# A change to a kernel

A Trainium2 kernel in raw Bass. Each change is traced through the code before it is run; then its result is given, and at the end why.

## The inputs

From the reference program:

~~~python
D_MODEL = 1024
BATCH = 1
SEQ = 2048
DEPTH = 1
DEC_BATCH = 8
DEC_SEQ = 1
PAST_LEN = 4096
PAGE_SIZE = 128
HEAD_DIM = 64
Q_BLOCK = 128
EPS = 1e-6
NEG_INF = -1e30
SCALE = HEAD_DIM ** -0.5
F32 = jnp.float32
A_WINDOWS = (128, 512, 2048)
A_DILATIONS = (1, 4, 16)
A_HPG = 2
A_HEADS = A_HPG * len(A_WINDOWS)
A_WIDTH = A_HEADS * HEAD_DIM
B_HEADS = 4
B_WIDTH = B_HEADS * HEAD_DIM
FGATE_BIAS0 = 8.0
C_HEADS = 6
C_INNER = C_HEADS * HEAD_DIM
C_GROUPS = 2
C_STATE = 128
C_CONV = 4
C_CONV_DIM = C_INNER + 2 * C_GROUPS * C_STATE
C_CHUNK = 128
MIX_WIDTH = A_WIDTH + B_WIDTH + C_INNER
D_FF = 2816
FFN_CONV = 3
REL_BUCKETS = 32
REL_MAX_DIST = 2048
IN_SIZES = (A_WIDTH, A_WIDTH, A_WIDTH, B_WIDTH, B_WIDTH, B_WIDTH, B_HEADS, C_INNER, C_CONV_DIM, C_HEADS)
IN_COLS = sum(IN_SIZES)
IN_SPLITS = tuple(int(s) for s in np.cumsum(IN_SIZES)[:-1])
kernel_name = "hybrid_dilated_fox_ssd_decoder_step"
~~~

The reference program's inputs, by name, type and shape:

~~~text
x_prompt: float32 [1, 2048, 1024]
x_sample: float32 [8, 1, 1024]
cache_win0: float32 [1, 8, 128, 2, 2, 64]
cache_win1: float32 [1, 8, 512, 2, 2, 64]
cache_win2: float32 [1, 8, 2048, 2, 2, 64]
cache_fox_kv: float32 [1, 320, 128, 2, 4, 64]
cache_fox_logf: float32 [1, 320, 128, 4]
state_ssm: float32 [1, 8, 6, 64, 128]
state_ssm_conv: float32 [1, 8, 3, 896]
state_ffn_conv: float32 [1, 8, 2, 2816]
page_table: int32 [8, 32]
rel_bias: float32 [32, 6]
ln_mix_w: float32 [1, 1024]
w_in: float32 [1, 1024, 3210]
fox_fgate_b: float32 [1, 4]
ssm_conv_w: float32 [1, 4, 896]
ssm_conv_b: float32 [1, 896]
ssm_dt_bias: float32 [1, 6]
ssm_A_log: float32 [1, 6]
ssm_D: float32 [1, 6]
ssm_norm_w: float32 [1, 384]
w_out: float32 [1, 1024, 1024]
ln_ffn_w: float32 [1, 1024]
w_up: float32 [1, 1024, 5632]
ffn_conv_w: float32 [1, 3, 2816]
ffn_conv_b: float32 [1, 2816]
w_down: float32 [1, 2816, 1024]
final_norm_w: float32 [1024]
~~~

## The kernel

This version passes the check below. Parts that the changes do not touch are left out, as marked.

~~~python
from contextlib import ExitStack, contextmanager
import numpy as np
import concourse.bass as bass
from concourse import mybir
F32 = mybir.dt.float32
F32R = mybir.dt.float32r
BF16 = mybir.dt.bfloat16
I32 = mybir.dt.int32
ALU = mybir.AluOpType
ACT = mybir.ActivationFunctionType
AX = mybir.AxisListType
P = 128
D_MODEL = 1024
KT = D_MODEL // P
SEQ = 2048
DEC = 8
TILES = SEQ // P
# ... lines 18 to 32 left out
C_INNER = C_HEADS * HD
C_GROUPS = 2
C_STATE = 128
C_CONV = 4
CONV_DIM = C_INNER + 2 * C_GROUPS * C_STATE
D_FF = 2816
FF_TILES = D_FF // P
FFN_CONV = 3
# ... lines 41 to 48 left out
class Steps:
    def __init__(self, sem):
        self.sem, self.base, self.n = sem, 0, 0
    def mark(self, ins, by=1):
        ins.then_inc(self.sem, by)
        self.n += by
    def link(self, eng, ins):
        self.mark(ins)
        eng.wait_ge(self.sem, self.base + self.n)
    @contextmanager
    def loop(self, i, trips, per_trip):
        base = self.base + self.n
        self.base, self.n = i * per_trip + base, 0
        yield
        assert self.n == per_trip, (self.n, per_trip)
        self.base, self.n = base + trips * per_trip, 0
# ... lines 65 to 76 left out
def project(nc, tag, w_d, xT_d, x_d, lnw_d, out_d, widths, rstd_all, first, beside=None):
# ... lines 78 to 80 left out
    with ExitStack() as ctx:
        def sb(name, shape, dt=F32):
            return ctx.enter_context(nc.sbuf_tensor(f"{tag}_{name}", shape, dt))
        def sem(name):
            return ctx.enter_context(nc.semaphore(f"{tag}_{name}"))
# ... lines 86 to 89 left out
        xT = sb("xT", [P, 2, KT, P])
# ... lines 91 to 110 left out
        dve = Steps(sem("dve"))
# ... lines 112 to 119 left out
        def _(sp):
            sp.dma_start(lnw[:], lnw_d).then_inc(lnw_landed, 16)
            def load(t, slot, use):
# ... lines 123 to 126 left out
                sp.dma_start(xT[:, slot], xT_d[bass.ds(t, 1)].rearrange("a p k n -> (a p) k n")
# ... lines 128 to 170 left out
        def _(v):
            def split_h(t, slot, use):
# ... lines 173 to 175 left out
                dve.link(v, v.tensor_tensor(hs[:], xT[:, slot], lnw[:].unsqueeze(2).to_broadcast([P, KT, P]),
# ... lines 177 to 180 left out
            def norm(t, slot):
                if first:
                    v.wait_ge(squared, t + 1)
                    dve.link(v, v.tensor_scalar(ssq[:, slot:slot + 1], ssq[:, slot:slot + 1], 1.0 / D_MODEL, EPS,
                                                ALU.mult, ALU.add))
# ... lines 186 to 191 left out
                    dve.link(v, v.tensor_scalar(nt[:, 1:2], nt[:, 2:3], -0.5, 1.5, ALU.mult, ALU.add))
# ... lines 193 to 239 left out
def gate_values(nc, pa, pb, gate_bias_d, gates, logf_p_d, logf_s_d, logf_stored):
    G = B_HEADS + C_HEADS
    with ExitStack() as ctx:
        def sb(name, shape, dt=F32):
            return ctx.enter_context(nc.sbuf_tensor(f"gv_{name}", shape, dt))
        def sem(name):
            return ctx.enter_context(nc.semaphore(f"gv_{name}"))
# ... lines 247 to 254 left out
        dve = Steps(sem("dve"))
# ... lines 256 to 272 left out
        def _(v):
            v.wait_ge(landed, 48)
            dve.link(v, v.tensor_tensor(z[:], z[:], bias[:].unsqueeze(1).to_broadcast([P, ALL_TILES, G]), ALU.add))
# ... lines 276 to 279 left out
            dve.link(v, v.tensor_scalar(ratio[:], u[:], 2.0, None, ALU.add))
# ... lines 281 to 284 left out
            for k in (15, 13, 11, 9, 7, 5, 3):
                dve.link(v, v.scalar_tensor_tensor(out=ser[:], in0=ser[:], scalar=1.0 / k, in1=sq[:],
                                                   op0=ALU.add, op1=ALU.mult))
            dve.link(v, v.scalar_tensor_tensor(out=ser[:], in0=ser[:], scalar=1.0, in1=ratio[:],
                                               op0=ALU.add, op1=ALU.mult))
            dve.link(v, v.tensor_scalar(z[:], z[:], 0.0, None, ALU.max))
            dve.link(v, v.scalar_tensor_tensor(out=gates[:], in0=ser[:], scalar=2.0, in1=z[:],
                                               op0=ALU.mult, op1=ALU.add))
# ... lines 293 to 296 left out
class Beside:
# ... lines 298 to 300 left out
    def until(self, slot):
        while self.next_slot is not None and self.next_slot <= slot:
            self.next_slot = next(self.steps, None)
def fox_stage(nc, pa, consts_d, gates, mb, table_d, index_d, kv_d, logf_pool_d, logf_s_d, lf_landed, logf_stored):
# ... lines 305 to 347 left out
    with ExitStack() as ctx:
        def sb(name, shape, dt=F32):
            return ctx.enter_context(nc.sbuf_tensor(f"fp_{name}", shape, dt))
        def ps(name, shape):
            return ctx.enter_context(nc.psum_tensor(f"fp_{name}", shape, F32))
        def sem(name):
            return ctx.enter_context(nc.semaphore(f"fp_{name}"))
# ... lines 355 to 438 left out
        dve = Steps(sem("dve"))
# ... lines 440 to 508 left out
        def decode_pool(pool):
# ... lines 510 to 517 left out
            def product(a, k):
# ... lines 519 to 523 left out
                pool.tensor_tensor(prod[:, n % 2], kv[:, at:at + QUART, 0],
                                   q_own[:, a // 2:a // 2 + 1].to_broadcast([P, QUART, F]), ALU.mult
# ... lines 526 to 532 left out
        def decode_vector(v):
# ... lines 534 to 541 left out
            v.tensor_copy(page_sum_b, page_sum[:].unsqueeze(3).to_broadcast([P, 2, H, P])).then_inc(sums_ready, 1)
# ... lines 543 to 552 left out
            dve.link(v, v.tensor_tensor(rest[:].rearrange("p b h g -> p (b h) g"),
                                        rest[:].rearrange("p b h g -> p (b h) g"),
                                        logf[:].rearrange("p b h -> p (b h)").unsqueeze(2)
                                        .to_broadcast([P, DEC * H, PAGES]), ALU.add))
# ... lines 557 to 565 left out
            def maximum(a):
                b, x = divmod(a, 2)
                v.wait_ge(reduced, (a + 1) * QUARTS)
                dve.link(v, v.scalar_tensor_tensor(out=s_dec[:, x], in0=s_dec[:, x], scalar=SCALE,
                                                   in1=rest[:, b, :, x * HALF:(x + 1) * HALF],
                                                   op0=ALU.mult, op1=ALU.add))
# ... lines 572 to 576 left out
            def shifted(a):
# ... lines 578 to 584 left out
                v.tensor_tensor(p_dec[:, x], s_dec[:, x], m_dec[:, x].unsqueeze(2).to_broadcast([P, H, HALF]),
                                ALU.subtract).then_inc(p_in, 1)
            def sums(a):
                b, x = divmod(a, 2)
                v.wait_ge(p_ready, a + 1)
                if x == 0:
# ... lines 591 to 595 left out
                    dve.link(v, v.tensor_tensor(den_dec[0:1, b], den_dec[0:1, b], extra[0:1, 0], ALU.add))
                else:
                    v.reduce_sum(den_part[:], p_dec[:, 1], AX.X)
                    dve.link(v, v.tensor_tensor(den_dec[:, b], den_dec[:, b], extra[:, 1], ALU.mult))
                    dve.link(v, v.tensor_tensor(den_dec[:, b], den_dec[:, b], den_part[:], ALU.add))
            def keep(a):
# ... lines 602 to 605 left out
                if x:
                    dve.link(v, v.tensor_tensor(whole, whole, extra[:, 1].unsqueeze(2).to_broadcast([P, H, HD]),
# ... lines 608 to 612 left out
                last = v.tensor_tensor(fresh if x else whole, o, mask4[:].unsqueeze(2).to_broadcast([P, H, HD]),
# ... lines 614 to 616 left out
                if x:
                    dve.link(v, v.tensor_tensor(whole, whole, fresh, ALU.add))
# ... lines 619 to 689 left out
        def _(pool):
# ... lines 691 to 700 left out
            for r in range(3):
                pool.tensor_copy(q_more[0:AUG, r], pattern[:].to_broadcast([AUG, QB])).then_inc(fixed, 1)
            beside = Beside(decode_pool(pool))
            for b in range(NBLK):
                for i in range(size[b]):
                    beside.until(first[b] + i)
                    if i == 2 and 3 <= b + 2 < NBLK:
                        pool.wait_ge(turned, first[b])
                        pool.tensor_copy(q_more[0:AUG, (b + 2) % 3], pattern[:].to_broadcast([AUG, QB])
# ... lines 710 to 712 left out
        def _(v):
# ... lines 714 to 723 left out
            for t in range(1, TILES):
                dve.link(v, v.tensor_tensor(total[:, t], total[:, t - 1], t_flat[:, t - 1], ALU.add))
# ... lines 726 to 762 left out
            def normalise(b):
# ... lines 764 to 768 left out
                v.tensor_tensor(o_tok[:, b % 2], o[:, :, 0:HD], rden[:, b % 2].unsqueeze(2).to_broadcast([P, 4, HD]),
# ... lines 770 to 788 left out
            for k, bank in enumerate((s_ps[0:1, 0], s_ps[0:1, 1], t_ps[0:1, 0], t_ps[0:1, 1])):
                last = v.tensor_tensor(out_dec[:, 2 * k:2 * k + 2].rearrange("p b (h e) -> p (b h) e", e=HD),
                                       bank.rearrange("p (h e) -> p h e", e=HD),
                                       rden_dec[:, 2 * k:2 * k + 2].rearrange("p b h -> p (b h)").unsqueeze(2)
                                       .to_broadcast([1, 2 * H, HD]), ALU.mult)
# ... lines 794 to 836 left out
        def _(pe):
# ... lines 838 to 887 left out
            def score_turned(b, i):
                (h, q), u = blocks[b], first[b] + i
                diag = max(-1, i - 4 * q)
                lo = max(0, diag) * P
# ... lines 892 to 898 left out
                out = t_ps[:, u % 2, 0:QB - lo]
                ks = slice(i * P, (i + 1) * P)
                pe.matmul(out, k_both[:, x, ks], q_both[:, b % 3, lo:QB], start=True, stop=False)
                last = pe.matmul(out, k_more[:, x, ks], q_more[:, b % 3, lo:QB], start=False, stop=(diag < 0))
# ... lines 903 to 956 left out
def local_stage(nc, pa, pb, consts_d, rel_d, onehot_d, toep_d, conv_d, heads_d, gates, ma, mc,
# ... lines 958 to 962 left out
    CT = CONV_DIM // P
    XT = C_INNER // P
    H = C_HEADS
    HG = H // C_GROUPS
    with ExitStack() as ctx:
        def sb(name, shape, dt=F32):
            return ctx.enter_context(nc.sbuf_tensor(name, shape, dt))
        def sem(name):
            return ctx.enter_context(nc.semaphore(name))
# ... lines 972 to 987 left out
        taps = sb("sp_taps", [P, CT, C_CONV + 1])
        heads = sb("sp_heads", [P, 2, H])
        a = sb("sp_a", [P, ALL_TILES, H])
        dt = sb("sp_dt", [P, ALL_TILES, H])
        e_cum = sb("sp_e_cum", [P, ALL_TILES, H])
        e_rest = sb("sp_e_rest", [P, ALL_TILES, H])
        e_all = sb("sp_e_all", [P, ALL_TILES, H])
# ... lines 995 to 1000 stand in the diff
        z_tanh = sb("sp_z_tanh", [P, C_INNER])
        xs = sb("sp_xs", [P, H, HD])
        xd = sb("sp_xd", [P, H, HD])
        xdd = sb("sp_xdd", [P, H, HD])
        skip = sb("sp_skip", [P, H, HD])
# ... lines 1006 to 1014 left out
        fin = sb("sp_fin", [P, XT, P])
        w_ps = ctx.enter_context(nc.psum_tensor("dp_w", [P, BANKS, 512], F32))
        m_ps = ctx.enter_context(nc.psum_tensor("sp_m_ps", [P, 5, 512], F32))
        conv_ps = m_ps[:, 0:2].rearrange("p a n -> p (a n)")
# ... lines 1019 to 1026 left out
        blk_landed = [sem(f"dp_landed{k}") for k in range(RAWS)]
        blk_stored = [sem(f"dp_stored{k}") for k in range(OUTS)]
        turned, qk_ready, q_cleared, scored, max_ready, top_ready, exped, p_turned, pT_ready, pv, o_ready = (
            sem(f"dp_{n}") for n in ("turned", "qk_ready", "q_cleared", "scored", "max_ready", "top_ready", "exped", "p_turned",
                                     "pT_ready", "pv", "o_ready"))
        setup, gates_a, gates_mm, gates_tmp, gates_exp, diag_ready = (sem(f"sp_{n}") for n in (
# ... lines 1033 to 1047 stand in the diff
        views = [lambda x: x.rearrange("(i u p) c -> i u p c", u=4, p=P),
                 lambda x: x.rearrange("(u p i) c -> i u p c", u=4, i=4),
                 lambda x: x.rearrange("(p i u) c -> i u p c", i=4, u=4)]
        def place(u):
            return u // TILES, (u % TILES) // 4, u % 4
        def before(u):
# ... lines 1054 to 1057 left out
        def chunk(s, back, phase):
            c = s // 3 - back
            return c if s % 3 == phase and 0 <= c < TILES else None
        @block.sync
        def _(sp):
# ... lines 1063 to 1076 left out
            def load_raw(c):
                if c >= 2:
                    sp.wait_ge(in_turned, c - 1)
                    sp.wait_ge(z_ready, c - 1)
# ... lines 1081 to 1085 left out
            sp.dma_start(taps[:], conv_d).then_inc(setup, 16)
# ... lines 1087 to 1098 left out
            for s in range(SLOTS + 2):
                if 3 <= s + 1 < UNITS:
                    load_blk(s + 1)
                c = chunk(s, -1, 0)
                if c is not None and c >= 2:
                    load_raw(c)
                u = unit(s, 4)
                if u is not None:
                    store_blk(u)
                c = chunk(s, 2, 0)
                if c is not None:
# ... lines 1110 to 1113 left out
            sp.dma_start(p_conv_d, xT[:, 1, :, P:P + C_CONV - 1]).then_inc(out_done, 16)
# ... lines 1115 to 1117 left out
            for k in range(OUTS):
                sp.wait_ge(blk_stored[k], 32 * (UNITS // OUTS))
        @block.gpsimd
        def _(pool):
            def mask(c):
                if c >= 1:
# ... lines 1124 to 1129 stand in the diff
            pool.wait_ge(gates_exp, 3)
            for s in range(SLOTS):
                c = chunk(s, 1, 0)
                if c is not None:
                    pool.wait_ge(xd_ready, c + 1)
                    if c >= 1:
                        pool.wait_ge(st_done, c)
                    pool.tensor_tensor(xdd[:], xd[:], e_rest[:, c + 1].unsqueeze(2).to_broadcast([P, H, HD]), ALU.mult
                                       ).then_inc(xdd_ready, 1)
                c = chunk(s, 1, 1)
                if c is not None:
# ... lines 1141 to 1144 left out
                    for g in range(C_GROUPS):
                        last = pool.tensor_tensor(mix[:, g * HG:(g + 1) * HG], decay[:, c % 2, g * HG:(g + 1) * HG],
                                                  cb[:, g].unsqueeze(1).to_broadcast([P, HG, P]), ALU.mult)
                    last.then_inc(mix_ready, 1)
                    if c >= 1:
                        pool.wait_ge(y_ready, c)
                    pool.tensor_tensor(skip[:], xs[:], heads[:, 1].unsqueeze(2).to_broadcast([P, H, HD]), ALU.mult
                                       ).then_inc(skip_ready, 1)
# ... lines 1153 to 1158 stand in the diff
            act.activation(heads[:, 0], heads[:, 0], ACT.Exp).then_inc(gates_exp, 1)
            act.wait_ge(gates_mm, 1)
            act.activation(e_cum[:].rearrange("p t h -> p (t h)"), y_ps[:, 0:ALL_TILES * H], ACT.Exp)
            act.activation(e_all[:].rearrange("p t h -> p (t h)"), st_ps[:, 0:ALL_TILES * H], ACT.Exp
                           ).then_inc(gates_exp, 1)
            act.wait_ge(gates_tmp, 2)
# ... lines 1165 to 1168 left out
            def exps(u):
# ... lines 1170 to 1172 left out
                lo = 0 if before(u) else P
                for h in range(2):
                    last = act.activation(probs[:, u % 2, h, lo:], s_sb[:, u % 2, h, lo:], ACT.Exp, scale=SCALE,
# ... lines 1176 to 1193 left out
            for s in range(SLOTS):
                now, back, phase = s // 3, s // 3 - 1, s % 3
                u = unit(s, 3)
                if u is not None:
                    copy_out(u)
                if phase == 0 and 0 <= back < TILES:
                    act.wait_ge(x_turned, back + 1)
                    if back >= 1:
                        act.wait_ge(skip_ready, back)
                        act.wait_ge(xd_ready, back)
                    act.activation(xs[:].rearrange("p h e -> p (h e)"), x_ps, ACT.Copy).then_inc(x_ready, 1)
                if phase == 0 and now < TILES:
# ... lines 1206 to 1211 stand in the diff
                        act.activation(xT[:, now % 2, lo:hi, C_CONV - 1:], m_ps[:, b, 0:(hi - lo) * P].rearrange(
                            "p (c n) -> p c n", n=P), ACT.Copy).then_inc(in_ready, 1)
                if phase == 1 and 0 <= back < TILES:
                    act.wait_ge(b_turned, back + 1)
                    if back >= 1:
# ... lines 1217 to 1219 left out
                if u is not None:
                    copy_qk(u)
                u = unit(s, 1)
                if u is not None:
                    exps(u)
                if phase == 0 and now < TILES:
                    act.wait_ge(seg_done, now + 1)
                    if now >= 2:
                        act.wait_ge(mix_ready, now - 1)
                    for g in range(C_GROUPS):
                        last = act.activation(decay[:, now % 2, g * HG:(g + 1) * HG].rearrange("p h n -> p (h n)"),
                                              seg_ps[:, g], ACT.Exp)
                    last.then_inc(decay_ready, 1)
                if phase == 0 and 0 <= s // 3 - 2 < TILES:
                    square(s // 3 - 2)
                if phase == 1 and now < TILES:
                    act.wait_ge(landed[now % 2], 16 * (now // 2 + 1))
# ... lines 1237 to 1252 stand in the diff
            v.wait_ge(dp_setup, 32)
            v.tensor_scalar(rel_b[:], rel[:].unsqueeze(2).to_broadcast([BUCKETS + 1, 2 * GROUPS, P]), 1.0 / SCALE, None,
                            ALU.mult).then_inc(rel_ready, 1)
            v.wait_ge(setup, 48)
            dve.link(v, v.tensor_scalar(taps[:], taps[:], 0.5, None, ALU.mult))
# ... lines 1258 to 1260 left out
            v.memset(xT[:, 0, :, 0:C_CONV - 1], 0.0).then_inc(gates_tmp, 1)
            v.sem_inc(halo_ready, 1)
            v.wait_ge(gates_exp, 1)
            dve.link(v, v.tensor_scalar(heads[:, 0], heads[:, 0], -1.0, None, ALU.mult))
            v.tensor_tensor(a[:], dt[:], heads[:, 0].unsqueeze(1).to_broadcast([P, ALL_TILES, H]), ALU.mult
# ... lines 1266 to 1272 left out
            v.scalar_tensor_tensor(out=flat, in0=flat, scalar=-1.0, in1=st_ps[:, 0:ALL_TILES * H],
                                   op0=ALU.mult, op1=ALU.add).then_inc(gates_tmp, 1)
            for c in range(CT):
                for j in range(C_CONV + 1):
                    last = v.tensor_scalar(diag[:, c, j], ident, taps[:, c, j:j + 1], None, ALU.mult)
            last.then_inc(diag_ready, 1)
            v.wait_ge(gates_exp, 3)
            def copy_p(u):
# ... lines 1281 to 1283 left out
                lo = 0 if before(u) else 1
                v.tensor_copy(pT[:, u % 2, :, lo:], w_ps[:, u % BANKS].rearrange("p (h k n) -> p h k n", h=2, k=2)
                              [:, :, lo:]).then_inc(pT_ready, 1)
            def maxima(u):
# ... lines 1288 to 1295 left out
                g, lo = u // TILES, 0 if before(u) else P
                for h in range(2):
                    last = v.tensor_tensor_reduce(
                        out=s_sb[:, u % 2, h, lo:], in0=w_ps[:, u % BANKS, 2 * P * h + lo:2 * P * (h + 1)],
                        in1=bias[:, 2 * g + h, lo:], scale=1.0, scalar=NEG, op0=ALU.add, op1=ALU.max,
                        accum_out=top[:, u % 2, h:h + 1])
# ... lines 1302 to 1314 stand in the diff
                if u is not None:
                    copy_p(u)
                u = unit(s, 1)
                if u is not None:
                    maxima(u)
                c = chunk(s, 1, 0)
                if c is not None:
                    v.wait_ge(x_ready, c + 1)
# ... lines 1323 to 1325 left out
                    v.tensor_tensor(xd[:], xs[:], dt[:, c + 1].unsqueeze(2).to_broadcast([P, H, HD]), ALU.mult
                                    ).then_inc(xd_ready, 1)
                c = chunk(s, 1, 1)
                if c is not None:
# ... lines 1330 to 1332 left out
                    v.tensor_tensor(cb[:], cb_ps, tri.unsqueeze(1).to_broadcast([P, C_GROUPS, P]), ALU.mult
                                    ).then_inc(cb_ready, 1)
                c = chunk(s, -1, 1)
                if c is not None:
                    v.wait_ge(in_ready, 2 * c)
                    if c >= 2:
                        v.wait_ge(conv_done, 2 * (c - 1))
# ... lines 1340 to 1345 stand in the diff
                c = chunk(s, 1, 2)
                if c is not None:
                    new = state[:, 1 - c % 2]
                    dve.link(v, v.tensor_tensor(new, state[:, c % 2],
                                                e_all[:, c + 1].unsqueeze(2).to_broadcast([P, H, HD]), ALU.mult))
                    v.wait_ge(st_done, c + 1)
                    v.tensor_tensor(new, new, st_ps.rearrange("p (h e) -> p h e", e=HD), ALU.add
                                    ).then_inc(state_ready, 1)
                    v.tensor_tensor(y[:, 0], off_ps.rearrange("p (h e) -> p h e", e=HD),
                                    e_cum[:, c + 1].unsqueeze(2).to_broadcast([P, H, HD]), ALU.mult
                                    ).then_inc(off_ready, 1)
                c = chunk(s, 0, 2)
                if c is not None:
                    activate(c, 0)
                    activate(c, 1)
                c = chunk(s, 1, 2)
                if c is not None:
                    v.wait_ge(off_ready, c + 1)
                    v.wait_ge(y_done, c + 1)
                    v.tensor_tensor(y[:, 1], y[:, 0], y_ps.rearrange("p (h e) -> p h e", e=HD), ALU.add
# ... lines 1366 to 1368 left out
                    dve.link(v, v.tensor_tensor(y[:, 0], y[:, 1], skip[:], ALU.add))
                    if c >= 2:
                        v.wait_ge(stored[c % 2], 16 * (c // 2))
                    v.wait_ge(z_ready, c + 1)
# ... lines 1373 to 1378 left out
        def _(pe):
# ... lines 1380 to 1423 left out
            def turn_in(c):
                pe.wait_ge(landed[c % 2], 16 * (c // 2 + 1))
                if c >= 1:
                    pe.wait_ge(s_ready, 2 * c)
                for k in range(CT):
                    last = pe.transpose(conv_ps[:, (k // 4) * 512 + (k % 4) * P:(k // 4) * 512 + (k % 4 + 1) * P],
                                        raw[:, c % 2, CX + k * P:CX + (k + 1) * P], ident)
                last.then_inc(in_turned, 1)
            def convolve(c, half):
                if c == 0:
                    pe.wait_ge(diag_ready, 1)
                pe.wait_ge(in_ready, 2 * c + half + 1)
# ... lines 1436 to 1442 stand in the diff
                        last = pe.matmul(at, diag[:, k, j], xT[:, c % 2, k, j:j + P], start=False,
                                         stop=(j == C_CONV - 1))
                last.then_inc(conv_done, 1)
            def turn_x(c):
                pe.wait_ge(s_ready, 2 * c + 1)
                if c >= 1:
                    pe.wait_ge(y_taken, c)
                for k in range(XT):
                    last = pe.transpose(x_ps[:, k * P:(k + 1) * P], sT[:, c % 2, k], ident)
                last.then_inc(x_turned, 1)
            def turn_b(c):
                pe.wait_ge(s_ready, 2 * c + 2)
                pe.wait_ge(x_ready, c + 1)
                for g in range(C_GROUPS):
                    last = pe.transpose(b_ps[:, g], sT[:, c % 2, XT + g], ident)
                last.then_inc(b_turned, 1)
                pe.wait_ge(in_ready, 2 * min(c + 2, TILES))
                for g in range(C_GROUPS):
                    last = pe.matmul(cb_ps[:, g], sT[:, c % 2, XT + g], sT[:, c % 2, XT + C_GROUPS + g],
# ... lines 1462 to 1474 left out
            def states(c):
# ... lines 1476 to 1480 left out
                for g in range(C_GROUPS):
                    at = slice(g * HG * HD, (g + 1) * HG * HD)
                    pe.matmul(off_ps[:, at], sT[:, c % 2, XT + C_GROUPS + g],
# ... lines 1484 to 1496 left out
            for s in range(SLOTS):
                now, back, phase = s // 3, s // 3 - 1, s % 3
                u = unit(s, 3)
                if u is not None:
                    value(u)
                u = unit(s, 2)
                if u is not None:
                    turn_p(u)
                u = unit(s, 1)
                if u is not None:
                    score(u)
                if phase == 0:
                    if 0 <= back < TILES:
                        turn_x(back)
                    if now < TILES:
                        turn_in(now)
                if phase == 1 and 0 <= back < TILES:
                    turn_b(back)
                if phase == 2 and 0 <= back < TILES:
                    states(back)
                u = unit(s, 0)
                if u is not None:
                    turn(u)
                if phase == 0 and now < TILES:
                    if now == 0:
                        pe.wait_ge(gates_exp, 3)
                    segments(now)
                if phase == 1 and now < TILES:
                    convolve(now, 0)
                if phase == 2:
                    if now < TILES:
                        convolve(now, 1)
# ... lines 1529 to 1532 left out
            for k in range(XT):
# ... lines 1534 to 1536 left out
def newton(v, dve, rstd, mean, root, tmp):
# ... lines 1538 to 1540 left out
    dve.link(v, v.tensor_scalar(tmp, tmp, -0.5, 1.5, ALU.mult, ALU.add))
# ... lines 1542 to 1555 left out
def out_project(nc, ma, mb, mc, x_d, w_d, consts_d, norm_w_d, lnw_d, x2_d, h2_d):
    H2 = 2 * GROUPS
    with ExitStack() as ctx:
        def sb(name, shape, dt=F32):
            return ctx.enter_context(nc.sbuf_tensor(f"op_{name}", shape, dt))
        def ps(name, shape):
            return ctx.enter_context(nc.psum_tensor(f"op_{name}_ps", shape, F32))
        def sem(name):
            return ctx.enter_context(nc.semaphore(f"op_{name}"))
# ... lines 1565 to 1616 left out
        dve = Steps(sem("dve"))
        pool_steps = Steps(sem("pool"))
# ... lines 1619 to 1650 left out
        def _(pool):
            pool.wait_ge(factors, 2)
            def body(t, slot, use, first, last):
# ... lines 1654 to 1660 left out
                pool_steps.link(pool, pool.tensor_tensor(c, c, c_now[:, slot:slot + 1].to_broadcast([P, C_INNER]), ALU.mult))
# ... lines 1662 to 1664 left out
                pool.tensor_tensor(m, m, share_now[:, slot].unsqueeze(2).to_broadcast([P, H2, HD]), ALU.mult
# ... lines 1666 to 1668 left out
        def _(act):
            def hi(k):
                act.wait_ge(w_landed[k % 2], 16 * (k // 2 + 1))
                act.activation(w_hi[:, k], w_raw[:, k % 2], ACT.Copy).then_inc(hi_ready, 1)
            hi(0), hi(1)
# ... lines 1674 to 1677 left out
            for k in range(2, KT):
                hi(k)
# ... lines 1680 to 1717 left out
        def _(v):
# ... lines 1719 to 1722 left out
            def lo(k):
# ... lines 1724 to 1726 left out
            lo(0), lo(1)
# ... lines 1728 to 1731 left out
            v.tensor_tensor(share[:], stats[:, :, :, 0:2], top[:].unsqueeze(2).to_broadcast(
# ... lines 1733 to 1735 left out
            for g in range(1, GROUPS):
                dve.link(v, v.tensor_tensor(part[:], share[:, :, g], stats[:, :, g, 2:4], ALU.mult))
                dve.link(v, v.tensor_tensor(whole[:], whole[:], part[:], ALU.add))
            dve.link(v, v.reciprocal(whole[:], whole[:]))
            v.tensor_tensor(share[:], share[:], whole[:].unsqueeze(2).to_broadcast([P, ALL_TILES, GROUPS, 2]),
                            ALU.mult).then_inc(factors, 1)
            v.tensor_scalar(c_sum[:], c_sum[:], 1.0 / C_INNER, EPS, ALU.mult, ALU.add).then_inc(c_mean, 1)
# ... lines 1743 to 1745 left out
            for k in range(2, KT):
                lo(k)
# ... lines 1748 to 1752 left out
            def residual(t, slot):
# ... lines 1754 to 1757 left out
                v.tensor_tensor(x2[:, slot], acc_ps[:, slot].rearrange("p a n -> p (a n)"), x[:, slot], ALU.add
                                ).then_inc(x2_ready, 1)
                v.wait_ge(squared, t + 1)
                dve.link(v, v.tensor_scalar(sq[:, slot:slot + 1], sq[:, slot:slot + 1], 1.0 / D_MODEL, EPS,
                                            ALU.mult, ALU.add))
# ... lines 1763 to 1767 left out
            def weigh(t, slot):
                v.wait_ge(turned, t + 2)
                v.wait_ge(h2_stored[slot], use_now[0] * 16)
                v.tensor_tensor(h2[:, slot].rearrange("p (a b) n -> p a b n", a=2), tr_ps[:],
                                lnw[:].rearrange("p (a b) -> p a b", a=2).unsqueeze(3).to_broadcast([P, 2, 4, P]),
# ... lines 1773 to 1827 left out
def channel_mixer(nc, tag, sample, first_tile, h2_d, x2_d, w_up_d, w_down_d, small_d, final_w_d,
# ... lines 1829 to 1840 left out
    with ExitStack() as ctx:
        def sb(name, shape, dt=F32):
            return ctx.enter_context(nc.sbuf_tensor(f"{tag}_{name}", shape, dt))
        def ps(name, shape):
            return ctx.enter_context(nc.psum_tensor(f"{tag}_{name}_ps", shape, F32))
        def sem(name):
            return ctx.enter_context(nc.semaphore(f"{tag}_{name}"))
# ... lines 1848 to 1889 left out
        dve = Steps(sem("dve"))
# ... lines 1891 to 2001 left out
        def _(v):
# ... lines 2003 to 2014 left out
            def convolve(i, s):
                n0 = (i * 2 + s) * nb
                taps = [small[:, s, k:k + 1] for k in range(FFN_CONV)]
# ... lines 2018 to 2022 left out
                for b in range(nb):
# ... lines 2024 to 2027 left out
                    dve.link(v, v.tensor_scalar(conv[:, 0:ws], gate[:, s, at[b]:at[b] + ws], taps[0], tap_b,
                                                ALU.mult, ALU.add))
                    if ws != w:
                        dve.link(v, v.tensor_scalar(conv[:, ws:w], before[0], taps[0], tap_b, ALU.mult, ALU.add))
                    for k in range(1, FFN_CONV):
                        last = v.scalar_tensor_tensor(out=conv[:, 0:ws], in0=gate[:, s, at[b] + k:at[b] + k + ws],
                                                      scalar=taps[k], in1=conv[:, 0:ws], op0=ALU.mult, op1=ALU.add)
                        if ws != w:
                            src = before[k] if k < HALO else gate[:, s, HALO + NT - DEC:HALO + NT]
                            last = v.scalar_tensor_tensor(out=conv[:, ws:w], in0=src, scalar=taps[k],
                                                          in1=conv[:, ws:w], op0=ALU.mult, op1=ALU.add)
# ... lines 2039 to 2062 left out
            def body(i):
# ... lines 2064 to 2068 left out
                for n in range(YT):
                    v.wait_ge(downed, i * YT + n + 2)
                    v.tensor_tensor(y[:, n], y[:, n], sums(n).rearrange("p a n -> p (a n)"), ALU.add
# ... lines 2072 to 2074 left out
            dve.link(v, v.tensor_scalar(sq[:], sq[:], 1.0 / D_MODEL, EPS, ALU.mult, ALU.add))
# ... lines 2076 to 2083 left out
        def _(pe):
            pe.sem_inc(upped, 2 * nb)
            pe.sem_inc(downed, 1)
            def project_up(i, s, half, ps_t, done):
                n0 = (i * 2 + s) * nb
                for b in range(nb):
                    if half == 0:
# ... lines 2091 to 2096 left out
                    for k in range(KT):
                        hi, lo = (w[:, s, k, half * P:(half + 1) * P] for w in (up_hi, up_lo))
                        pe.matmul(out, hi, h_hi[:, k, cs], start=(k == 0), stop=False)
                        pe.matmul(out, hi, h_lo[:, k, cs], start=False, stop=False)
                        last = pe.matmul(out, lo, h_hi[:, k, cs], start=False, stop=(k == KT - 1))
# ... lines 2102 to 2125 left out
def dilated_decode(nc, pa, consts_d, rel_d, onehot_d, caches, ma):
    NB2 = DEC * 2
    with ExitStack() as ctx:
        def sb(name, shape, dt=F32):
            return ctx.enter_context(nc.sbuf_tensor(f"dd_{name}", shape, dt))
        def ps(name, shape):
            return ctx.enter_context(nc.psum_tensor(f"dd_{name}_ps", shape, F32))
        def sem(name):
            return ctx.enter_context(nc.semaphore(f"dd_{name}"))
# ... lines 2135 to 2151 left out
        bias_mm, s_ready, m_ready, p_ready, own_ready, exp_done = (sem(n) for n in (
            "bias_mm", "s_ready", "m_ready", "p_ready", "own_ready", "exp_done"))
        den_mm, weighed, o_mm, done, stored = (sem(n) for n in ("den_mm", "weighed", "o_mm", "done", "stored"))
        dve = Steps(sem("dve"))
# ... lines 2156 to 2174 left out
        def _(pool):
            pool.wait_ge(s_ready, 1)
# ... lines 2177 to 2184 left out
        def _(v):
# ... lines 2186 to 2188 left out
            for g in range(GROUPS):
# ... lines 2190 to 2194 left out
                for part, k in ((s, g), (s_own, GROUPS)):
                    last = v.scalar_tensor_tensor(out=part[:, g], in0=part[:, g], scalar=SCALE,
                                                  in1=bias[:, k, 2 * g:2 * g + 2].unsqueeze(1).to_broadcast([P, DEC, 2]),
                                                  op0=ALU.mult, op1=ALU.add)
                dve.link(v, last)
            v.sem_inc(s_ready, 1)
# ... lines 2201 to 2205 left out
            for g in range(GROUPS):
                if g >= 2:
                    v.wait_ge(o_mm, g - 1)
                v.tensor_tensor(prod[:, g % 2].rearrange("p b (h e) -> p b h e", e=HD),
                                kv[:, g, :, 1].rearrange("p b (h e) -> p b h e", e=HD),
                                p[:, g].unsqueeze(3).to_broadcast([P, DEC, 2, HD]), ALU.mult).then_inc(weighed, 1)
            v.wait_ge(den_mm, 1)
            n = GROUPS * NB2
            v.tensor_tensor(stat[:, :, :, 2:4], den_ps[0:1, 0:n].rearrange("p (g b h) -> p g b h", g=GROUPS, h=2),
                            p_own[0:1], ALU.add)
            dve.link(v, v.tensor_copy(stat[:, :, :, 0:2], m[0:1]))
            for g in range(GROUPS):
                r = row[:, g].rearrange("p b (h e) -> p b h e", e=HD)
                dve.link(v, v.tensor_tensor(r, own[0:1, :, 2, g * P:(g + 1) * P].rearrange("p b (h e) -> p b h e", e=HD),
                                            p_own[0:1, g].unsqueeze(3).to_broadcast([1, DEC, 2, HD]), ALU.mult))
                v.wait_ge(o_mm, g + 1)
                flat = row[:, g].rearrange("p b c -> p (b c)").rearrange("p (a n) -> p a n", a=2)
                dve.link(v, v.tensor_tensor(flat, flat, o_ps[0:1, g % 2], ALU.add))
# ... lines 2224 to 2243 left out
def ssd_decode(nc, pb, consts_d, conv_rows_d, conv_state_d, heads_d, gates, state_d, bounce_d,
               s_ssm_d, s_conv_d, mc):
    H = C_HEADS
    XT = C_INNER // P
    NCV = C_CONV - 1
    with ExitStack() as ctx:
        def sb(name, shape, dt=F32):
            return ctx.enter_context(nc.sbuf_tensor(f"sd_{name}", shape, dt))
        def ps(name, shape):
            return ctx.enter_context(nc.psum_tensor(f"sd_{name}_ps", shape, F32))
        def sem(name):
            return ctx.enter_context(nc.semaphore(f"sd_{name}"))
        ident = sb("ident", [P, P])
        taps = sb("taps", [DEC, C_CONV + 1, CONV_DIM])
# ... lines 2258 to 2265 left out
        col = sb("col", [P, 3, XT, DEC])
        bc = sb("bc", [P, XT, 2, DEC, C_STATE])
        state = sb("state", [P, XT, DEC, C_STATE])
        upd = sb("upd", [P, XT, DEC, C_STATE])
        yT = sb("yT", [P, XT, DEC])
# ... lines 2271 to 2274 left out
        landed, a_ready, exp_done, conv_ready, tanh_ready, bounced, bc_landed, spread_ready = (sem(n) for n in (
            "landed", "a_ready", "exp_done", "conv_ready", "tanh_ready", "bounced", "bc_landed", "spread_ready"))
        turned, state_ready, yT_ready, y_turned, y_ready, squared, stored, out_done = (sem(n) for n in (
            "turned", "state_ready", "yT_ready", "y_turned", "y_ready", "squared", "stored", "out_done"))
        dve = Steps(sem("dve"))
        block = ctx.enter_context(nc.Block())
        @block.sync
        def _(sp):
            sp.dma_start(ident[:], consts_d[:, IDENT]).then_inc(landed, 16)
            sp.dma_start(taps[:], bcast(conv_rows_d.tensor, 0, [[CONV_DIM, C_CONV + 1], [1, CONV_DIM]], DEC)
# ... lines 2285 to 2288 left out
            for t in range(XT):
# ... lines 2290 to 2297 left out
            for t in range(XT):
                for half in range(2):
                    g = (2 * t + half) // (H // C_GROUPS)
                    for k in range(2):
                        sp.dma_start(bc[half * HD:(half + 1) * HD, t, k],
                                     bcast(bounce_d.tensor, (k * C_GROUPS + g) * C_STATE, [[W, DEC], [1, C_STATE]], HD)
                                     ).then_inc(bc_landed, 16)
            for t in range(XT):
# ... lines 2306 to 2310 left out
            sp.wait_ge(out_done, 16 * (XT + 3))
        @block.scalar
        def _(act):
            act.wait_ge(landed, 16 * (XT + 5))
# ... lines 2315 to 2317 left out
            act.activation(z[:], raw[:, CZ:CX], ACT.Tanh, scale=0.5)
            act.wait_ge(conv_ready, 1)
            act.activation(tmp[:], conv[:], ACT.Tanh).then_inc(tanh_ready, 1)
# ... lines 2321 to 2323 left out
        def _(v):
            v.wait_ge(landed, 16 * (XT + 5))
            dve.link(v, v.tensor_scalar(taps[:], taps[:], 0.5, None, ALU.mult))
# ... lines 2327 to 2330 left out
            v.tensor_tensor(conv[:], conv[:], taps[:, C_CONV], ALU.add).then_inc(conv_ready, 1)
# ... lines 2332 to 2337 left out
            v.wait_ge(tanh_ready, 1)
# ... lines 2339 to 2353 left out
            v.wait_ge(bc_landed, 16 * 4 * XT)
            full = [P, DEC, C_STATE]
            for t in range(XT):
# ... lines 2357 to 2359 left out
                v.tensor_tensor(state[:, t], state[:, t], upd[:, t], ALU.add).then_inc(state_ready, 1)
# ... lines 2361 to 2369 left out
        def _(pe):
            pe.wait_ge(landed, 16 * (XT + 5))
# ... lines 2372 to 2464 left out
        for half in range(2):
# ... lines 2466 to 2558 left out
~~~

## The check

Each version is built for the chip and then run in the instruction-level simulator with its race detector on. The run must end, and the outputs must be finite and agree with the reference within bounds. A version can fail by a data race, a semaphore race, a deadlock, NaN or inf, wrong values, a read of memory that it has not written, or a refusal by the build. The simulator fills memory that was never written with NaN and refuses most reads of bytes that still belong to an earlier tile.

## Change 1, to the kernel above

~~~diff
--- before.py
+++ after.py
@@ -995,6 +995,8 @@
         raw = sb("sp_raw", [P, 2, CDT])
         xT = sb("sp_xT", [P, 2, CT, C_CONV - 1 + P])
         diag = sb("sp_diag", [P, CT, C_CONV + 1, P])
+        x_conv = sb("sp_x_conv", [P, XT, P])
+        x_part = sb("sp_x_part", [P, P])
         tanh = sb("sp_tanh", [P, CT, P])
         sT = sb("sp_sT", [P, 2, CT, P])
         z2 = sb("sp_z2", [P, 2, C_INNER])
@@ -1033,15 +1035,15 @@
             "setup", "gates_a", "gates_mm", "gates_tmp", "gates_exp", "diag_ready"))
         landed = [sem("sp_landed0"), sem("sp_landed1")]
         stored = [sem("sp_stored0"), sem("sp_stored1")]
-        (in_turned, in_ready, halo_ready, conv_done, tanh_ready, s_ready, z_tanh_ready, z_ready, x_turned, x_ready, b_turned,
+        (in_turned, in_ready, halo_ready, conv_done, x_conv_ready, x_conv_low, tanh_ready, s_ready, z_tanh_ready, z_ready, x_turned, x_ready, b_turned,
          b_ready, xd_ready, xdd_ready, mask_ready, seg_done, decay_ready, cb_done, cb_ready, mix_ready, st_done, off_ready,
          y_done, y_taken, y_ready, state_ready, skip_ready, squared) = (sem(f"sp_{n}") for n in (
-             "in_turned", "in_ready", "halo_ready", "conv_done", "tanh_ready", "s_ready", "z_tanh_ready", "z_ready",
+             "in_turned", "in_ready", "halo_ready", "conv_done", "x_conv_ready", "x_conv_low", "tanh_ready", "s_ready", "z_tanh_ready", "z_ready",
              "x_turned", "x_ready", "b_turned", "b_ready", "xd_ready", "xdd_ready", "mask_ready", "seg_done", "decay_ready", "cb_done",
              "cb_ready", "mix_ready", "st_done", "off_ready", "y_done", "y_taken", "y_ready", "state_ready", "skip_ready",
              "squared"))
         fin_turned, fin_ready, out_done = sem("sp_fin_turned"), sem("sp_fin_ready"), sem("sp_out_done")
-        dve = Steps(sem("sp_dve"))
+        dve, gps = Steps(sem("sp_dve")), Steps(sem("sp_gps"))
         block = ctx.enter_context(nc.Block())
         ident = consts[:, IDENT]
         tri = consts[:, TRI_LE]
@@ -1124,6 +1126,22 @@
                     pool.wait_ge(seg_done, c)
                 pool.tensor_tensor(a_mask[:], consts[:, TRI_GT].unsqueeze(1).to_broadcast([P, H, P]),
                                    a[:, c + 1].unsqueeze(2).to_broadcast([P, H, P]), ALU.mult).then_inc(mask_ready, 1)
+            def convolve_x(c):
+                pool.wait_ge(in_ready, 2 * c + 1)
+                pool.wait_ge(halo_ready, c + 1)
+                if c >= 1:
+                    pool.wait_ge(s_ready, 2 * c - 1)
+                k = XT - 1
+                def tap(j):
+                    return taps[:, k, j:j + 1].to_broadcast([P, P])
+                gps.link(pool, pool.tensor_tensor(x_conv[:, k], xT[:, c % 2, k, 0:P], tap(0), ALU.mult))
+                gps.link(pool, pool.tensor_tensor(x_conv[:, k], x_conv[:, k], tap(C_CONV), ALU.add))
+                for j in range(1, C_CONV):
+                    gps.link(pool, pool.tensor_tensor(x_part[:], xT[:, c % 2, k, j:j + P], tap(j), ALU.mult))
+                    last = pool.tensor_tensor(x_conv[:, k], x_conv[:, k], x_part[:], ALU.add)
+                    if j < C_CONV - 1:
+                        gps.link(pool, last)
+                last.then_inc(x_conv_ready, 1)
             pool.wait_ge(setup, 48)
             pool.wait_ge(gates_a, 1)
             mask(0)
@@ -1153,6 +1171,9 @@
                 c = chunk(s, -1, 2)
                 if c is not None:
                     mask(c)
+                c = chunk(s, 0, 1)
+                if c is not None:
+                    convolve_x(c)
         @block.scalar
         def _(act):
             act.wait_ge(gates_tmp, 1)
@@ -1206,6 +1227,8 @@
                     act.wait_ge(in_turned, now + 1)
                     if now >= 2:
                         act.wait_ge(conv_done, 2 * (now - 1))
+                        act.wait_ge(x_conv_ready, now - 1)
+                        act.wait_ge(x_conv_low, now - 1)
                         act.wait_ge(halo_ready, now)
                     for b in range(2):
                         lo, hi = 4 * b, min(4 * b + 4, CT)
@@ -1237,16 +1260,16 @@
                     if now >= 1:
                         act.wait_ge(z_ready, now)
                     act.activation(z_tanh[:], raw[:, now % 2, CZ:CX], ACT.Tanh, scale=0.5).then_inc(z_tanh_ready, 1)
-                    act.wait_ge(conv_done, 2 * now + 1)
+                if phase == 2 and now < TILES:
+                    act.wait_ge(x_conv_ready, now + 1)
+                    act.wait_ge(x_conv_low, now + 1)
                     if now >= 1:
                         act.wait_ge(s_ready, 2 * now - 1)
-                    act.activation(tanh[:, 0:4].rearrange("p c n -> p (c n)"), conv_ps[:, 0:4 * P], ACT.Tanh
-                                   ).then_inc(tanh_ready, 1)
-                if phase == 2 and now < TILES:
+                    act.activation(tanh[:, 0:XT], x_conv[:], ACT.Tanh).then_inc(tanh_ready, 1)
                     act.wait_ge(conv_done, 2 * now + 2)
                     if now >= 1:
                         act.wait_ge(s_ready, 2 * now)
-                    act.activation(tanh[:, 4:].rearrange("p c n -> p (c n)"), conv_ps[:, 4 * P:CT * P], ACT.Tanh
+                    act.activation(tanh[:, XT:].rearrange("p c n -> p (c n)"), conv_ps[:, XT * P:CT * P], ACT.Tanh
                                    ).then_inc(tanh_ready, 1)
         @block.vector
         def _(v):
@@ -1302,13 +1325,31 @@
                 dve.link(v, last)
                 v.tensor_scalar(neg[:, u % 2], top[:, u % 2], -SCALE, None, ALU.mult).then_inc(max_ready, 1)
                 v.tensor_scalar(out[:, u % OUTS, P:P + 2], top[:, u % 2], SCALE, None, ALU.mult).then_inc(top_ready, 1)
+            def convolve_low(c):
+                v.wait_ge(in_ready, 2 * c + 1)
+                v.wait_ge(halo_ready, c + 1)
+                if c >= 1:
+                    v.wait_ge(s_ready, 2 * c - 1)
+                for k in range(XT - 1):
+                    last = v.tensor_scalar(x_conv[:, k], xT[:, c % 2, k, 0:P], taps[:, k, 0:1],
+                                           taps[:, k, C_CONV:C_CONV + 1], ALU.mult, ALU.add)
+                dve.link(v, last)
+                for j in range(1, C_CONV):
+                    for k in range(XT - 1):
+                        last = v.scalar_tensor_tensor(out=x_conv[:, k], in0=xT[:, c % 2, k, j:j + P],
+                                                      scalar=taps[:, k, j:j + 1], in1=x_conv[:, k],
+                                                      op0=ALU.mult, op1=ALU.add)
+                    if j < C_CONV - 1:
+                        dve.link(v, last)
+                    else:
+                        last.then_inc(x_conv_low, 1)
             def activate(c, half):
-                lo, hi = 4 * half, min(4 * half + 4, CT)
+                lo, hi = (XT, CT) if half else (0, XT)
                 v.wait_ge(tanh_ready, 2 * c + half + 1)
                 if c >= 2:
                     v.wait_ge(st_done, c - 1)
-                v.scalar_tensor_tensor(out=sT[:, c % 2, lo:hi], in0=tanh[:, lo:hi], scalar=1.0,
-                                       in1=conv_ps[:, lo * P:hi * P].rearrange("p (c n) -> p c n", n=P),
+                pre = conv_ps[:, XT * P:CT * P].rearrange("p (c n) -> p c n", n=P) if half else x_conv[:]
+                v.scalar_tensor_tensor(out=sT[:, c % 2, lo:hi], in0=tanh[:, lo:hi], scalar=1.0, in1=pre,
                                        op0=ALU.add, op1=ALU.mult).then_inc(s_ready, 1)
             for s in range(SLOTS):
                 u = unit(s, 2)
@@ -1340,6 +1381,7 @@
                     v.tensor_copy(xT[:, c % 2, :, 0:C_CONV - 1], xT[:, 1 - c % 2, :, P:]).then_inc(halo_ready, 1)
                 c = chunk(s, 0, 1)
                 if c is not None:
+                    convolve_low(c)
                     v.wait_ge(z_tanh_ready, c + 1)
                     v.scalar_tensor_tensor(out=z2[:, c % 2], in0=z_tanh[:], scalar=1.0, in1=raw[:, c % 2, CZ:CX],
                                            op0=ALU.add, op1=ALU.mult).then_inc(z_ready, 1)
@@ -1436,7 +1478,7 @@
                 pe.wait_ge(halo_ready, c + 1)
                 if half and c >= 1:
                     pe.wait_ge(cb_ready, c)
-                for k in range(4 * half, min(4 * half + 4, CT)):
+                for k in range(*((4, CT) if half else (XT, 4))):
                     at = conv_ps[:, k * P:(k + 1) * P]
                     pe.matmul(at, diag[:, k, C_CONV], consts[:, ONES], start=True, stop=False)
                     for j in range(C_CONV):
~~~

### Trace

1. The hunks in order.
 - Two SBUF buffers are added: `x_conv` [P, 3, P] and `x_part` [P, P].
 - Semaphores `x_conv_ready`, `x_conv_low` and `sp_gps` (for `gps`) are added, the first two at the same place in both tuples.
 - Pool gains `convolve_x(c)`, tile k=2, called last in slots 3n+1.
 - ACT gains two waits before it overwrites `xT`.
 - ACT's first tanh moves from phase 1 to phase 2 and reads `x_conv`; its second covers tiles 3..6 of `conv_ps`. The `conv_done` 2*now+1 wait is gone.
 - DVE gains `convolve_low(c)`, tiles 0 and 1, called in slot 3n+1; `activate` splits at XT.
 - PE half 0 now does only tile 3.

2. Constants: C_INNER = 384, so XT = 3; CONV_DIM = 896, so CT = 7. `conv_ps` is two banks: tiles 0..3 in bank 0, tiles 4..6 in bank 1. `range(*(XT, 4))` gives k=3 and `range(4, 7)` gives 4, 5, 6. Pool k=2, DVE k=0,1 and PE 3..6 cover every tile once. `last` is set in both halves, so `conv_done` still rises by two per chunk.

3. Is the arithmetic the same? PE forms `diag[:, k, C_CONV]` times ones plus the sum over j of tap j times `xT[..., j:j+P]`. DVE starts with `xT[..., 0:P]` times tap 0 plus tap 4, then adds taps 1..3. Pool does tap 0, then adds tap 4, then product and add for j=1,2,3. The halved `taps` are in place: `dve.link(v, v.tensor_scalar(taps[:], taps[:], 0.5, ...))` precedes the `xT` memset on DVE. The formula 0.5x(1 + tanh(0.5x)) is unchanged, since `activate` multiplies (tanh + 1) by the same pre-activation.

4. First reads at c=0. Pool and DVE read halo columns 0:3 of slot 0, written by the memset. `v.sem_inc(halo_ready, 1)` follows that memset separately, and a sequencer increment does not prove that the memset completed. Is it then possible for Pool to read too early? The memset itself carries `.then_inc(gates_tmp, 1)`, ACT begins with `act.wait_ge(gates_tmp, 1)`, and Pool and DVE both pass `wait_ge(gates_exp, 3)` before their slots, which ACT's increments meet only after that wait. The memset and the scaled taps are therefore complete by that chain. Columns 3: of tiles 0..3 come from ACT's copy b=0, and `in_ready` 2c+1 = 1 covers it.

5. Pool chain, c=0: seven links (tap 0, bias, then mult and add for j=1 and 2, then mult for j=3); the eighth instruction increments `x_conv_ready`. Each dependent pair has a wait between, as the Trainium skill's GPSIMD page asks for where cores differ. At c=1, `s_ready` >= 1 comes from `activate(0,0)`, which followed ACT's tanh, which waited for `x_conv_ready` 1. So the last add of c=0 is finished before `x_conv[:, 2]` or `x_part` is rewritten, and both readers of tile 2 are done. At c=15, the wait is `s_ready` >= 29 = 2*14+1, half 0 of chunk 14. The pattern holds throughout.

6. DVE chain: for each j two independent instructions write tiles 0 and 1; `dve.link(v, last)` then waits on the second. The engine is a strict FIFO, so the first of the pair precedes it. The last pair increments `x_conv_low` on k=1. The `s_ready` 2c-1 wait protects `x_conv[:, 0:2]` against the ACT and DVE reads of chunk c-1. Pool writes tile 2 while DVE writes 0 and 1, which are different bytes.

7. Overwriting `xT`. ACT at now=2 writes slot 0 columns 3:, last read by chunk 0: PE (`conv_done` 2), Pool (`x_conv_ready` 1), DVE (`x_conv_low` 1) and the halo copy of chunk 1 (`halo_ready` 2 = now). All four are waited for. The halo copy writes columns 0:3 and has only a `conv_done` wait printed: does Pool's read of those columns escape it? For c=2 the copy is in slot 4. DVE passed `tanh_ready` 1 in slot 2 (`activate(0,0)`), and ACT raised that after `x_conv_ready` >= 1. Pool's read is finished; DVE's own reads fed `x_conv_low`, which the same tanh waited for. At c=15 the copy sits in slot 43 and `activate(13,0)` in slot 41, the same gap.

8. PSUM bank 0. It is now read later: ACT's second tanh reads columns 384..895, across banks 0 and 1, after `conv_done` 2now+2, when tiles 3..6 are complete. The removed 2now+1 wait is implied by this one. DVE's half 1 reads the same range after `tanh_ready` 2c+2, so ACT has finished. PE's next write of bank 0, `turn_in(c+1)`, waits for `s_ready` 2(c+1), which is that very DVE instruction. Convolve half 0 waits for `in_ready` 2c+1, ACT's read of bank 0. No engine pair meets in a bank there. Reading across banks is allowed by the Trainium skill's advanced-details page.

9. `cb_ps`: only convolve half 1 waits for `cb_ready`, and `turn_b` waits for `in_ready`, which points to bank 1; its definition is left out. Chunk c's half-1 reads end at `s_ready` 2c+2, for which `turn_b(c)` waits first. In the next slot, half 1 comes after `cb_ready`, and the new tanh comes after that half. No new overlap arises.

10. `sT` and `tanh`. `turn_x` needs tiles 0..2 at `s_ready` 2c+1: half 0 writes exactly these. `turn_b` reads 3..6 at 2c+2, and half 1 writes them. ACT rewrites `tanh[:, 0:3]` after `s_ready` 2now-1 and `tanh[:, 3:]` after 2now, matching the new split.

11. Could the new chain deadlock? Slot 3n+1, n=5 (slot 16): Pool first does mix and skip for chunk 4, which need `cb_ready` and `decay_ready` from PE, DVE and ACT work in slots 15 and 16, and `y_ready` 4 from slot 14. DVE does `cb` of chunk 4 before `convolve_low(5)`. The latter needs `in_ready` 11 (ACT slot 15), `halo_ready` 6 (DVE slot 13) and `s_ready` 9 (slot 14). `convolve_x(5)` needs the same. In slot 17 ACT waits for `x_conv_ready` 6 and `x_conv_low` 6, both due in slot 16, and for `conv_done` 12 from PE slot 17. PE there runs `states(4)` then half 1 with `cb_ready` 5. DVE was already doing both `activate` calls in phase 2, after the state update of chunk 4, which needs only `st_done` 5. No cycle appears in the printed waits. At n=0 and n=15 fewer waits apply.

12. Operand rules. Pool uses `tensor_tensor` on SBUF only, with a [P,1] broadcast. DVE uses two fp32 pointer scalars in `tensor_scalar`, and half 1 has a single PSUM input. Everything starts at partition 0, so the quadrant hang is not in question. `x_conv[:]` and `tanh[:, 0:XT]` are both [P,3,P]. Space grows by 2048 bytes per partition; the total cannot be formed from printed lines.

13. Semaphores: `x_conv_ready` has Pool alone, `x_conv_low` DVE alone, `sp_gps` Pool alone, and each rises in its engine's order, so no wait can be met by a different increment.

14. Weighing: no fault was found. The riskiest new access is Pool's read of the halo columns of `xT` against DVE's later halo copy; `v.wait_ge(tanh_ready, 2 * c + half + 1)`, behind ACT's `act.wait_ge(x_conv_ready, now + 1)`, closes it. The remaining doubt is the unprinted SBUF total and bank layout. The forecast is that the version passes.

Verdict before the run: it passes the check (chance of passing: 87 in 100).

### Result

The version passed the check. It also gave the right result on a Trainium2 chip.

## Why change 1 passed

A near version failed with a data race:

~~~text
RaceCondition: Single-core race (core 0)
READ(sp_x_conv) without proper synchronization with prior op WRITE(sp_x_conv) which is DVE instruction #928, but this READ is only synchronized with DVE instructions through #891.
Prior Instruction I-11974 : DVE TensorScalarPtr wait:S[sp_halo_ready]>=1 out=[dt.float32@sp_x_conv_set:[[384, 128], [1, 128]]] in=[dt.float32@sp_xT_set:[[1834, 128], [1, 128]], dt.float32@sp_taps_set:[[35, 128], [1, 1]], dt.float32@sp_taps_set+4:[[35, 128], [1, 1]]] op0=AluOpType.mult reverse0=False op1=AluOpType.add reverse1=False apply_transpose=False is_tensor_scalar_addr=False is_scalar_tensor_tensor=False is_tensor_tensor_scan=False negate_second_output=False 
[cut]
~~~

From that version to this one:

~~~diff
--- before.py
+++ after.py
@@ -1332,6 +1332,7 @@
                     v.wait_ge(s_ready, 2 * c - 1)
                 for k in range(XT - 1):
-                    v.tensor_scalar(x_conv[:, k], xT[:, c % 2, k, 0:P], taps[:, k, 0:1], taps[:, k, C_CONV:C_CONV + 1],
-                                    ALU.mult, ALU.add)
+                    last = v.tensor_scalar(x_conv[:, k], xT[:, c % 2, k, 0:P], taps[:, k, 0:1],
+                                           taps[:, k, C_CONV:C_CONV + 1], ALU.mult, ALU.add)
+                dve.link(v, last)
                 for j in range(1, C_CONV):
                     for k in range(XT - 1):
~~~

The most breakable place is the accumulation in `convolve_low`. The `tensor_scalar` pair writes `x_conv[:, 0]` and `x_conv[:, 1]`, and the j=1 `scalar_tensor_tensor` pair reads them back as `in1` on the same engine. The line that keeps this right is `dve.link(v, last)` between the pairs: it increments `sp_dve` on the k=1 write and waits. VectorE takes instructions in order, so the k=0 write is covered as well, and the checker accepted that.

The near version lacks exactly that link. Its message names `WRITE(sp_x_conv)`, DVE instruction #928, with the reader synchronized only through #891. The `TensorScalarPtr` writes at offset 0 of `sp_x_conv` after `sp_halo_ready` >= 1, so it is the k=0 write of c=0. The cut message does not print the reader; it is likely the j=1, k=0 `scalar_tensor_tensor`.

The deciding rule is the checker's, as the message shows: on VectorE, program order does not make a same-engine read-after-write safe; a semaphore wait or an explicit drain does. The Trainium skill's VectorE page likewise says that the DRAIN after each op does not, though it counts one intervening op as removing the stale read.

The remaining accesses are ordered too. The links after j=1 and j=2 and the increment of `x_conv_low` after j=3 finish DVE's chain, Pool links its own, and ACT waits for both before its tanh.

The trace in hindsight. Step 6 decided it: the pairs on DVE are separated by `dve.link(v, last)`. It speaks of "each j" and does not single out the initial `tensor_scalar` pair, which is the one the near version left bare. Step 14 ranked the halo columns as riskiest instead.

Step 7 is false in "has only a `conv_done` wait printed": `v.wait_ge(in_ready, 2 * c)` is printed before it. Its ordering conclusion stands. Step 11 is false in placing the `decay_ready` work for chunk 4 in slots 15 and 16: ACT writes `decay[:, now % 2, ...]` in phase 0 with `now = s // 3`, so that of chunk 4 is written in slot 12. The earlier slot leaves its conclusion on deadlock unharmed.

Step 9 on the bank of `cb_ps` and the space total in step 12 rested on left-out lines. The build settles that the buffers fit, and the version passed the check and gave the right result on a chip.

To carry over. When an accumulation moves to VectorE as a chain of instructions that reread their output, check for a semaphore wait after the initialising write as well as between the later taps.
